# A change to a kernel

A Trainium2 kernel in raw Bass. Each change is traced through the code before it is run; then its result is given, and at the end why.

## The inputs

From the reference program:

~~~python
D_MODEL = 1024
BATCH = 1
SEQ = 256
DEPTH = 2
N_NSA_HEADS = 8
N_NSA_KV = 2
NSA_GROUP = N_NSA_HEADS // N_NSA_KV
N_SB_HEADS = 4
N_FOX_HEADS = 4
HEAD_DIM = D_MODEL // (N_NSA_HEADS + N_SB_HEADS + N_FOX_HEADS)
MIX_WIDTH = (N_NSA_HEADS + N_SB_HEADS + N_FOX_HEADS) * HEAD_DIM
ROPE_DIM = HEAD_DIM // 4
ROPE_THETA = 500000.0
CMP_BLOCK = 32
CMP_STRIDE = 16
CMP_HIDDEN = HEAD_DIM
SEL_BLOCK = 64
SEL_TOPK = 16
WINDOW = 512
Q_BLOCK = 128
SEL_Q_BLOCK = 32
MEM_LEN = 256
N_MEM_HEADS = 4
MEM_HEAD_DIM = 64
D_FF = 2816
CONV_WIDTH = 3
EPS = 1e-6
NSA_Q = N_NSA_HEADS * HEAD_DIM
NSA_KV = N_NSA_KV * HEAD_DIM
NSA_GATES = 3 * N_NSA_HEADS
SB_W = N_SB_HEADS * HEAD_DIM
FOX_W = N_FOX_HEADS * HEAD_DIM
IN_COLS = NSA_Q + 6 * NSA_KV + NSA_GATES + 3 * SB_W + 3 * FOX_W + N_FOX_HEADS
GRID_W = 64
CTX_LEN = 256
N_MIXERS = 2
RET_HEADS = 4
RET_QK_DIM = D_MODEL // RET_HEADS
RET_V_DIM = 2 * D_MODEL // RET_HEADS
RET_CHUNK = 128
DECAY_EXP_FWD = 5.0
DECAY_EXP_BWD = 5.5
def setup_inputs(seed=0):
    out = dict(first_inputs(seed))
    for name, value in second_inputs(seed + 1).items():
        if name != "x":
            out[name + "_2"] = value
    return out
def setup_inputs(seed=0):
    import zlib
    import numpy as np
    out = dict(_drawn_inputs(seed))
    spreads = {}
    factors = {'norm_mix': 3.144,
     'b_forget': 3.522,
     'cmp_pe_k': 8.0,
     'norm_cross': 8.0,
     'norm_mem': 8.0,
     'conv_b': 4.748,
     'norm_mix_2': 3.9,
     'norm_ffn_2': 6.535,
     'final_norm_2': 2.715}
    for name, (base, spread) in spreads.items():
        noise = np.random.default_rng([zlib.crc32(name.encode()), seed]).standard_normal(out[name].shape)
        drawn = base * np.exp(spread * noise) if base else spread * noise
        out[name] = __import__('jax').numpy.asarray(drawn.astype(out[name].dtype))
    for name, factor in factors.items():
        out[name] = (out[name] * factor).astype(out[name].dtype)
    return out
~~~

## The kernel

This version passes the check below. Parts that the changes do not touch are left out, as marked.

~~~python
import numpy as np
from contextlib import ExitStack
import concourse.bass as bass
from concourse import mybir
S = 256
D = 1024
KB = D // 128
DEPTH = 2
DH = 64
D_FF = 2816
FB = D_FF // 128
NC_BLK = 16
# ... lines 13 to 15 left out
EPS = 1e-6
# ... lines 17 to 21 left out
FIRST = ["qkv", "mk", "out", "mq", "mv", "mo", "up", "down"]
# ... lines 23 to 33 left out
def stage_table():
    table, r, p, j = [], 0, 0, 0
    for name, i, n, ada in STAGES:
        steps = n // 2
# ... lines 38 to 45 left out
TABLE, N_STREAM = stage_table()
# ... lines 47 to 55 left out
def _take(n):
    _v[0] += n
    return _v[0] - n
V_MIX = _take(2 * KB)
# ... lines 60 to 66 left out
V_ADAB = _take(2 * 48)
V_MIX2 = _take(2 * KB)
V_FFN2 = _take(2 * KB)
V_CW2 = _take(3 * KB)
V_FINAL = _take(KB)
V_FINAL1 = _take(KB)
NV = _v[0]
# ... lines 74 to 79 stand in the diff
C_NONE = _take(128)
C_MQK = _take(128)
C_MKQ = _take(128)
C_CMP = _take(2 * NC_BLK)
C_BM = _take(8)
C_SUM4 = _take(2 * NC_BLK)
C_SUMG = _take(28)
NCONST = _v[0]
def constants():
# ... lines 89 to 103 left out
        for g in range(2):
            c[:, C_BM + 2 * j + g] = (np.arange(128) // NC_BLK == g * 4 + j) & (np.arange(128) % NC_BLK < N_CMP)
# ... lines 106 to 111 stand in the diff
    ang = inv[:, None] * np.arange(S)[None, :]
    cos, sin = np.ones((64, S)), np.zeros((64, S))
# ... lines 114 to 120 left out
    for half, pos in enumerate((t // 64, t % 64)):
# ... lines 122 to 135 left out
class Chain:
    def __init__(self, eng, sem):
        self.eng, self.sem, self.n, self.i, self.per = eng, sem, 0, None, 0
    def value(self):
        return self.n if self.i is None else self.i * self.per + self.n
    def link(self, ins):
        ins.then_inc(self.sem, 1)
        self.n += 1
        self.eng.wait_ge(self.sem, self.value())
# ... lines 145 to 149 left out
def transformer(nc, xT_d, memT_d, ctxT_d, cond_d, stream_d, vecs_d, const_d, rope1_d, rope2_d, decay_d,
# ... lines 151 to 154 left out
    with ctx:
        def sb(name, shape, dt=F32):
            return ctx.enter_context(nc.sbuf_tensor(name, shape, dt))
        def sem(name):
            return ctx.enter_context(nc.semaphore(name))
# ... lines 160 to 164 left out
        AHs = sb("AH", [128, KB, 2, S + 2], F32R)
        ALs = sb("AL", [128, KB, 2, S + 2], F32R)
        AH, AL = AHs[:, :, :, 0:S], ALs[:, :, :, 0:S]
        scr = sb("scr", [128, 8, S])
        scr1, scr2 = scr[:, 0:4, :], scr[:, 4:8, :]
        rms = sb("rms", [128, S])
        rstd1 = sb("rstd", [128, S + 2])
        rstd = rstd1[:, 0:S]
        rstd_m = sb("rstd_m", [128, S])
        vecs = sb("vecs", [128, NV])
        const = sb("const", [128, NCONST])
# ... lines 176 to 186 left out
        CC = sb("CC", [128, S])
# ... lines 188 to 197 left out
        cvs = sb("cv", [128, 2, S + 2])
        cv = cvs[:, :, 0:S]
        prod = sb("prod", [128, S])
        PcT = prod
        crow = sb("crow", [128, PIECE])
        mod = sb("mod", [128, DEPTH * 48])
        modc = sb("modc", [128, 2 * KB])
        gs = sb("gs", [128, 6, KB])
# ... lines 206 to 208 left out
        def at(name, shape, kb, dt=F32):
            return nc.alloc_sbuf_tensor_at(name, shape, dt, offset=arena_at + kb * 1024)
        P = at("P", [128, 22, S], 0)
        memT = at("memT", [128, KB, S], 48)
        MH = at("MH", [128, KB, S], 0, F32R)
        ML = at("ML", [128, KB, S], 8, F32R)
# ... lines 215 to 224 left out
        us = mk
        Vm = at("Vm", [128, 4, 128], 64)
        swapped = [at("swapped0", [128, 2, S], 66), mq]
# ... lines 228 to 230 left out
        FH = at("FH", [128, FB, S], 0, F32R)
        FL = at("FL", [128, FB, S], 22, F32R)
# ... lines 233 to 238 stand in the diff
        V2L = at("V2L", [128, 4, 512], 48, F32R)
        GL = at("GL", [128, 16, S], 8, F32R)
        GH = at("GH", [128, 16, S], 56, F32R)
        D2 = at("D2", [128, 2, 4 * S], 72)
        rope2 = at("rope2", [128, 4 * S], 56)
        ctxT = at("ctxT", [128, KB, S], 48)
# ... lines 245 to 248 left out
        accs = ctx.enter_context(nc.psum_tensor("accs", [128, 4, 512], F32))
        projs = ctx.enter_context(nc.psum_tensor("projs", [128, 2, 512], F32))
        acc = [accs[:, i, :] for i in range(4)]
        proj = [projs[:, i, :] for i in range(2)]
        ob = [ctx.enter_context(nc.psum_tensor(f"ob{i}", [128, 512], F32)) for i in range(2)]
        misc = ob[1]
# ... lines 255 to 260 stand in the diff
        in_rope1, in_rope2, in_gw, in_w1v, in_w1k, in_w2 = (
            sem(n) for n in ("in_rope1", "in_rope2", "in_gw", "in_w1v", "in_w1k", "in_w2"))
# ... lines 263 to 265 left out
        consumed = sem("consumed")
        wh_ready = sem("wh_ready")
        mm_done = sem("mm_done")
        bank_free = [sem("bank_free0"), sem("bank_free1")]
        sq_ready, sq_used, rms_ready = sem("sq_ready"), sem("sq_used"), sem("rms_ready")
        t_ready, nh_ready, nl_ready = sem("t_ready"), sem("nh_ready"), sem("nl_ready")
        x_ready = sem("x_ready")
# ... lines 273 to 277 left out
        swap_used, cos_done, rope_done = sem("swap_used"), sem("cos_done"), sem("rope_done")
# ... lines 279 to 290 left out
        in_cond, mod_ready, ret_sc, ret_w, ret_o, ret_g, ret_sq, ret_ms, ret_rms, ret_t, ret_h, ret_l = (
            sem(n) for n in ("in_cond", "mod_ready", "ret_sc", "ret_w", "ret_o", "ret_g", "ret_sq", "ret_ms", "ret_rms", "ret_t", "ret_h", "ret_l"))
        y_ready, out_done, ret_v = sem("y_ready"), sem("out_done"), sem("ret_v")
        both_ready = sem("both_ready")
# ... lines 295 to 300 stand in the diff
        ret_wh, ret_wl, ret_vh = sem("ret_wh"), sem("ret_wl"), sem("ret_vh")
        still_ready = sem("still_ready")
# ... lines 303 to 318 left out
        def tiles(un):
            return ((0, 0, 256), (1, 256, 256)) if un["kind"] == "full" else ((0, 0, 128), (1, 128, 256))
# ... lines 321 to 329 stand in the diff
            return scr[:, 4 * (u % 2):4 * (u % 2) + 4, :].rearrange("p (g a) n -> p g (a n)", g=2)
        def mod_of(layer, c):
            return mod[:, 48 * layer + KB * c:48 * layer + KB * c + KB]
        def is_first(step):
            return type(step) is int and step == 0
        def loop(eng, steps, step, chain=None, per=0, peel=0):
            for i in range(peel):
                step(i, False)
            if steps > 1:
                with eng.Fori(peel, steps - 1) as i:
# ... lines 340 to 342 left out
                if chain:
                    chain.leave(steps - 1)
# ... lines 345 to 351 stand in the diff
            sp.dma_start(x[:, 4:8, :], xT_d[:, 4:8, :]).then_inc(in_x2, 16)
            for r in range(RING):
                sp.dma_start(ring[:, r, :], stream_d[r]).then_inc(arrived[r], 16)
                if r == 2:
                    sp.dma_start(vecs[:, V_MIX + KB:], vecs_d[:, V_MIX + KB:]).then_inc(in_vec, 16)
                    sp.dma_start(const[:, early:], const_d[:, early:]).then_inc(in_const, 16)
                if r == 3:
                    sp.dma_start(memT[:], memT_d).then_inc(in_mem, 16)
                if r >= LAG:
                    sp.wait_ge(arrived[r - LAG], 16)
                    sp.sem_inc(loaded, 1)
# ... lines 363 to 383 left out
        def _(act):
# ... lines 385 to 396 left out
            def weights(k, evac=None, per=0, peel=0, before=None, tail=None, after=None, evac_first=False, banks=True, late=None, raw=None):
                st = TABLE[k]
                def step(i, last):
                    if last and raw:
                        split_ahead(TABLE[k + 1]["r0"] + 1)
                        act.wait_ge(mm_done, i * 2 + (st["p0"] + 1))
                        split_both(TABLE[k + 1]["r0"])
                        raw()
                        return
                    if late and is_first(i):
                        late()
                    if late and is_first(i) and not last:
                        for s in range(2):
                            act.wait_ge(mm_done, st["p0"] + s + 1)
                            split(next_piece(st, i, s), s)
                        if evac:
                            evac(0, 0)
                        return
                    for s in range(2):
                        if last and s == 1 and tail:
                            tail()
                        act.wait_ge(mm_done, i * 2 + (st["p0"] + s + 1))
                        if before:
                            before(i, s)
                        if evac and evac_first:
                            evac(i, s)
                        if not last:
                            split(next_piece(st, i, s), s)
                        elif k + 1 < len(TABLE):
                            split(TABLE[k + 1]["r0"] + s, s)
                        if late and evac and s == 0 and type(i) is int and i == 1:
                            evac(0, 1)
                            continue
                        if late and evac and s == 1 and type(i) is int and i == 1:
                            evac(1, 0)
                        if evac and not evac_first:
                            evac(i, s)
                if after:
                    for i in range(st["steps"]):
                        step(i, i + 1 == st["steps"])
                        after(i)
                else:
                    loop(act, st["steps"], step, chain, per, peel)
                if evac and banks:
                    n["q"] += st["steps"]
# ... lines 442 to 444 left out
            def copy_to(dst, scale=1.0):
                def evac(i, s):
                    A(dst(i * 2 + s), proj[s][:, 0:S], ACT.Copy, scale=scale).then_inc(bank_free[s], 1)
# ... lines 448 to 457 left out
            def squares(blocks):
                def go():
                    act.preload_act_table(ACT.Sqrt)
                    for kb in range(KB):
                        x_is(n["x"] + kb // blocks + 1)
                        square(x, n["norm"], kb)
                return go
            def root():
                act.wait_ge(sq_used, 8 * n["norm"] + 8)
                A(rms[:], misc[:, 0:S], ACT.Sqrt, bias=eps, scale=1.0 / D).then_inc(rms_ready, 1)
                n["norm"] += 1
            def raw_high(gain, kb, sel):
                A(high_of(kb, sel), x[:, kb, :], ACT.Copy, scale=gain[:, kb:kb + 1]).then_inc(nh_ready, 1)
            def raw_squares():
                for kb in range(KB):
                    A(scr[:, kb, :], x[:, kb, :], ACT.Square).then_inc(sq_ready, 1)
                act.preload_act_table(ACT.Sqrt)
                act.wait_ge(sq_used, 8 * n["norm"] + 8)
# ... lines 476 to 496 stand in the diff
                A(AH[:, kb, sel, :], scr2[:, kb % 4, :], ACT.Identity,
                  bias=0.0 if shift is None else shift[:, kb:kb + 1]).then_inc(nh_ready, 1)
            def norm(src, shift=None, sel=0, final=False, squared=False, ahead=None, between=None):
                if not squared:
                    for kb in range(KB):
                        square(src, n["norm"], kb)
# ... lines 503 to 570 left out
            for i in range(DEPTH):
                k0 = i * len(FIRST)
                if i == 0:
                    gain = vecs[:, V_MIX:V_MIX + KB]
# ... lines 575 to 693 left out
                def up(step, s):
# ... lines 695 to 703 left out
                    A(cv[:, s, :], us[:, s, :], ACT.Identity, bias=cb, scale=w2).then_inc(tap_ready, 1)
# ... lines 705 to 708 left out
                    if s == 1:
                        act.wait_ge(conv_ready, step * 2 + (n["conv"] + 1))
                        A(cv[:, 0, :], cv[:, 0, :], ACT.Silu).then_inc(silu_ready, 1)
                weights(k0 + 6, up, peel=2, late=raw_root)
                upper(FB - 1, n["pair"] + FB)
                n["pair"] += FB
                n["conv"] += 2 * FB
# ... lines 716 to 723 stand in the diff
                    if s == 0:
                        if is_first(step):
                            act.preload_act_table(ACT.Silu)
                        act.wait_ge(bank_free[0], step + (n["q"] + 2))
                        A(cv[:, 0, :], cv[:, 0, :], ACT.Silu, bias=cvs[:, 0, S:S + 1]).then_inc(silu_ready, 1)
                    else:
                        upper(step, step + (n["pair"] + 1))
                weights(k, swiglu, peel=2, late=raw_root)
                n["pair"] += FB
                if layer == 0:
                    raw_norm(k + 1, gs[:, 2, :], 0, 1, shift=mod_of(1, 0), ready=3)
# ... lines 735 to 763 stand in the diff
            def context(step):
                if step in (0, 1):
# ... lines 766 to 789 stand in the diff
            def decayed_high(h):
                act.wait_ge(ret_w, 2 * h + 2)
                A(W2H[:, h, :, :], scr1, ACT.Copy).then_inc(ret_wh, 1)
            def ret_squares(h):
                act.wait_ge(ret_o, h + 1)
                for b in range(2):
                    A(scr2[:, 2 * b:2 * b + 2, :].rearrange("p a n -> p (a n)"), ob[b][:], ACT.Square).then_inc(ret_sq, 1)
            def ret_root(h):
                act.wait_ge(ret_ms, h + 1)
                A(rms[:], proj[0][:, S:2 * S], ACT.Sqrt, bias=eps, scale=1.0 / (32 * 512)).then_inc(ret_rms, 1)
            def ret_quarters(h):
                act.wait_ge(ret_q, h + 1)
                A(rms[:], proj[0][:, 0:S], ACT.Copy).then_inc(ret_qs, 1)
# ... lines 803 to 856 left out
        def _(dve):
# ... lines 858 to 866 left out
            def bank(step, s):
                return acc[2 + s] if type(step) is int and step == 1 else proj[s]
# ... lines 869 to 891 left out
            def weights(k, evac=None, per=0, peel=False, before=None, gate=None, into_x=False, after=None, raw=None, ahead=None, late=None):
# ... lines 893 to 974 left out
                if evac:
                    n["q"] += st["steps"]
            def lower(step, count):
                dve.wait_ge(fh_ready, count)
                V.tensor_tensor(FL[:, step, :], prod[:], FH[:, step, :].bitcast(F32), ALU.subtract).then_inc(fl2_ready, 1)
            def root(dst=None):
# ... lines 981 to 988 stand in the diff
            def raw_lows(gain, sel, shift=None):
                m = n["split"]
# ... lines 991 to 998 stand in the diff
            def low(m, kb, sel=0, shift=None):
                dve.wait_ge(nh_ready, 8 * m + kb + 1)
                hi = AH[:, kb, sel, :].bitcast(F32)
                if shift is None:
                    V.tensor_tensor(AL[:, kb, sel, :], scr2[:, kb % 4, :], hi, ALU.subtract).then_inc(nl_ready, 1)
                else:
                    V.scalar_tensor_tensor(out=AL[:, kb, sel, :], in0=scr2[:, kb % 4, :], scalar=shift[:, kb:kb + 1],
                                           in1=hi, op0=ALU.add, op1=ALU.subtract).then_inc(nl_ready, 1)
            def norm(src, gain, sel=0, shift=None, final=None):
# ... lines 1008 to 1073 left out
            V.memset(fw[:], 0.0).then_inc(setup_v, 1)
            V.memset(kcmp[:], 0.0).then_inc(setup_v, 1)
            V.memset(rstd1[:, S:S + 2], 1.0).then_inc(setup_v, 1)
# ... lines 1077 to 1082 stand in the diff
                    dve.wait_ge(in_gain, 16)
                    dve.wait_ge(in_x, 16)
                    dve.wait_ge(in_x2, 16)
                    raw_lows(vecs[:, V_MIX:V_MIX + KB], 0)
# ... lines 1087 to 1089 left out
                def sine(part, nb):
                    dve.wait_ge(in_swap[part % 2], 32 * (2 * i + part // 2 + 1))
                    V.tensor_tensor(cv[:, 0:nb, :], swapped[part % 2][:, 0:nb, :],
                                    rope1[:, 1, :].unsqueeze(1).to_broadcast([128, nb, S]), ALU.mult).then_inc(swap_used, 1)
                    dve.wait_ge(swap_used, 4 * i + part + 1)
# ... lines 1095 to 1193 left out
                def up(step, s):
# ... lines 1195 to 1199 left out
                    V.scalar_tensor_tensor(out=cv[:, s, 2:S], in0=us[:, s, 0:S - 2], scalar=vecs[:, bass.ds(j + cw, 1)],
                                           in1=cv[:, s, 2:S], op0=ALU.mult, op1=ALU.add).then_inc(conv_ready, 1)
                    if s == 1:
# ... lines 1203 to 1206 left out
                        V.tensor_tensor(prod[:], cv[:, 0, :], cv[:, 1, :], ALU.mult).then_inc(prod_ready, 1)
                weights(k0 + 6, up, per=2, before=taken, late=root)
# ... lines 1209 to 1211 left out
                n["silu"] += FB
                n["gated"] += FB
# ... lines 1214 to 1248 stand in the diff
                    if s == 1:
                        dve.wait_ge(bank_free[1], step + (n["q"] + 2))
                        dve.wait_ge(silu_ready, step + (n["silu"] + 1))
                        dve.wait_ge(fl2_ready, step + n["gated"])
                        V.scalar_tensor_tensor(out=prod[:], in0=cv[:, 1, :], scalar=cvs[:, 1, S:S + 1], in1=cv[:, 0, :],
                                               op0=ALU.add, op1=ALU.mult).then_inc(prod_ready, 1)
# ... lines 1255 to 1261 left out
                if layer == 0:
                    weights(k + 1, gate=mod_of(layer, 5), into_x=True, raw=(gs[:, 2, :], 0, mod_of(1, 0)), ahead=lambda: modulations(2))
                else:
# ... lines 1265 to 1306 stand in the diff
                if h:
                    dve.wait_ge(ret_wl, h)
                for b in range(2):
                    V.tensor_tensor(scr1[:, 2 * b:2 * b + 2, :].rearrange("p a n -> p (a n)"), proj[b],
                                    D2[:, h % 2, 512 * b:512 * b + 512], ALU.mult).then_inc(ret_w, 1)
            def decayed_low(h):
                dve.wait_ge(ret_wh, h + 1)
                V.tensor_tensor(W2L, scr1, W2H[:, h, :, :].bitcast(F32), ALU.subtract).then_inc(ret_wl, 1)
# ... lines 1315 to 1407 left out
        def _(pool):
# ... lines 1409 to 1419 left out
            for i in range(DEPTH):
                def compressed_rows(which, blk, out):
                    pe0 = V_PE + (2 * i + which) * CMP_L
                    for g in range(2):
                        own = slice(64 * g, 64 * g + 64)
                        src = P[own, blk, :].rearrange("p (n r) -> p r n", r=16)
# ... lines 1426 to 1464 left out
            rot = 0
# ... lines 1466 to 1477 left out
        def _(pe):
            T = nc.tensor
            n = dict(norm=0, split=0, raw=0, q=0, u=0, soft=0, o=0, bank=0)
            def mm(out, lhsT, rhs, start, stop):
                return T.matmul(out, lhsT, rhs, start=start, stop=stop, skip_group_check=True)
            def turn_over(count, bank=ob[0]):
                for _ in range(count):
                    mm(bank[:], still[:, 0:128], still[:], True, True)
# ... lines 1486 to 1489 left out
            def sum_squares(kb, bank=misc):
                pe.wait_ge(sq_ready, 8 * n["norm"] + kb + 1)
                mm(bank[:, 0:S], ones, scr1[:, kb % 4, :], kb == 0, kb == KB - 1).then_inc(sq_used, 1)
            def norm(split=True):
                n["split"] += split
                for kb in range(KB):
# ... lines 1496 to 1506 stand in the diff
                normed = 8 * (n["split"] - 1)
                def step(i, banks=proj, ago=0):
                    for s in range(2):
                        pe.wait_ge(wh_ready, i * 2 + (st["p0"] + s + 1))
                        if banks is proj:
                            pe.wait_ge(bank_free[s], i + (q - ago))
# ... lines 1513 to 1515 left out
                        pe.wait_ge(consumed, piece_place(st, i, s) + 1)
# ... lines 1517 to 1535 left out
                def raw_step():
# ... lines 1537 to 1547 left out
                    else:
                        for kb in range(KB):
                            pe.wait_ge(nh_ready, normed + kb + 1)
                            for s in range(2):
                                mm(proj[s][:, 0:w], upper(0, kb) if s == 0 else WX[:, 128 * kb:128 * kb + 128], hi(kb), kb == 0, False)
                    for kb in range(KB):
# ... lines 1554 to 1567 stand in the diff
                    n["raw"] += 1
                alone = min(3, st["steps"]) if raw else 1 if st["ada"] or fresh else 0
                if raw:
                    raw_step()
                elif fresh:
# ... lines 1573 to 1592 left out
            def add(k, hi, lo, after_first=None, until=None):
                st = TABLE[k]
                def half(t):
# ... lines 1596 to 1648 left out
            def attend(units, before=None, fill=0, between=None, free=None):
# ... lines 1650 to 1681 left out
                def turn(v):
                    u, un = u0 + v, units[v]
                    prob = prob_of(u)
                    if un["kind"] == "stick":
                        pe.wait_ge(cut_ready, sum(w["kind"] == "stick" for w in units[:v + 1]) + n["stick"])
                        for g in range(2):
                            bank, sp = scores_of(u)[:, g, :], prob[:, g, :]
# ... lines 1689 to 1691 left out
                        for g in range(2):
                            bank = scores_of(u)[:, g, :]
# ... lines 1694 to 1705 left out
                def values(v):
                    u, un = u0 + v, units[v]
                    bank = ob[(n["o"]) % 2]
# ... lines 1709 to 1746 left out
            X = lambda buf: (lambda kb: buf[:, kb, 0, :])
# ... lines 1748 to 1750 left out
            for i in range(DEPTH):
                k0 = i * len(FIRST)
# ... lines 1753 to 1878 left out
                pe.wait_ge(bank_free[0], n["q"] + 1)
                pe.wait_ge(bank_free[1], n["q"] + 1)
                attend(units_memory(), between=memory_values)
                pe.wait_ge(ol_ready, n["o"])
                add(k0 + 5, lambda s0, s: AH[:, s0 * 2 + s, 0, :], lambda s0, s: AL[:, s0 * 2 + s, 0, :])
                make(k0 + 6, M(AH), M(AL), raw=True)
                add_gated(k0 + 7, FB * i, FB)
            K = DEPTH * len(FIRST)
# ... lines 1887 to 1907 stand in the diff
                if h == 0:
                    for s in range(2):
                        pe.wait_ge(bank_free[s], n["q"] + 1)
                    pe.wait_ge(rope_done, 4 * DEPTH + 8)
# ... lines 1912 to 1997 left out
    kb, nb = w.shape[0] // 128, w.shape[1] // 128
# ... lines 1999 to 2045 left out
    for at, (name, i, n, per_step) in enumerate(STAGES):
# ... lines 2047 to 2049 left out
        for step in range(st["steps"]):
# ... lines 2051 to 2056 left out
    for at, name in ((V_MIX, "norm_mix"), (V_CROSS, "norm_cross"), (V_MEM, "norm_mem"), (V_FFN, "norm_ffn"),
                     (V_CW, "conv_w"), (V_CB, "conv_b"), (V_ADAB, "ada_b_2"),
                     (V_MIX2, "norm_mix_2"), (V_FFN2, "norm_ffn_2"), (V_CW2, "conv_w_2")):
# ... lines 2060 to 2063 left out
        for which, name in ((0, "cmp_pe_k"), (1, "cmp_pe_v")):
# ... lines 2065 to 2089 left out
~~~

## The check

Each version is built for the chip and then run in the instruction-level simulator with its race detector on. The run must end, and the outputs must be finite and agree with the reference within bounds. A version can fail by a data race, a semaphore race, a deadlock, NaN or inf, wrong values, a read of memory that it has not written, or a refusal by the build. The simulator fills memory that was never written with NaN and refuses most reads of bytes that still belong to an earlier tile.

## Change 1, to the kernel above

~~~diff
--- before.py
+++ after.py
@@ -74,6 +74,7 @@
 _v[0] = 0
 C_ONES = _take(128)
 C_EPS = _take(1)
+C_EPS2 = _take(1)
 C_ID = _take(128)
 C_TRI = _take(128)
 C_NTRI = _take(128)
@@ -106,6 +107,7 @@
     c[:, C_SUM4:C_SUM4 + 2 * NC_BLK] = p % (2 * NC_BLK) == np.arange(2 * NC_BLK)[None, :]
     c[:, C_SUMG:C_SUMG + 28] = p % 32 == np.arange(28)[None, :]
     c[:, C_EPS] = EPS
+    c[:, C_EPS2] = EPS * EPS
     return c
 def rope_first():
     inv = 500000.0 ** (-np.arange(8, dtype=np.float64) / 8)
@@ -233,6 +235,9 @@
         Q2 = at("Q2", [128, 8, S], 0)
         G2 = at("G2", [128, 16, S], 8)
         K2 = at("K2", [128, 8, 2 * S], 24)
+        RH = at("RH", [128, KB, S + 2], 24, F32R)
+        RL = at("RL", [128, KB, S + 2], 33, F32R)
+        g2e = at("g2e", [128, KB, 32], 44)
         W2H = at("W2H", [128, RET_HEADS, 4, S], 24, F32R)
         W2L = WX[:].rearrange("p (a n) -> p a n", a=4)
         V2H = at("V2H", [128, 4, 512], 40, F32R)
@@ -255,6 +260,7 @@
         ident = const[:, C_ID:C_ID + 128]
         ones = const[:, C_ONES:C_ONES + 128]
         eps = const[:, C_EPS:C_EPS + 1]
+        eps2 = const[:, C_EPS2:C_EPS2 + 1]
         in_gain = sem("in_gain")
         in_x, in_x2, in_mem, in_vec, in_ones, in_const, in_ctx = (
             sem(n) for n in ("in_x", "in_x2", "in_mem", "in_vec", "in_ones", "in_const", "in_ctx"))
@@ -295,6 +301,7 @@
         sum_ready, ms_done, gl_ready, gate_sum, conv_ready = (
             sem(n) for n in ("sum_ready", "ms_done", "gl_ready", "gate_sum", "conv_ready"))
         bank_done = sem("bank_done")
+        sq2_used, sum2_ready, ms2_done, q_ready = sem("sq2_used"), sem("sum2_ready"), sem("ms2_done"), sem("q_ready")
         end_sum, end_diag, end_rstd = sem("end_sum"), sem("end_diag"), sem("end_rstd")
         vm_ready = sem("vm_ready")
         ret_q, ret_qs = sem("ret_q"), sem("ret_qs")
@@ -321,9 +328,11 @@
         def scores_of(u):
             return accs[:, 2 - 2 * (u % 2):4 - 2 * (u % 2), :]
         def high_of(kb, sel):
-            return MH[:, kb, :] if sel == 2 else AH[:, kb, sel, :]
+            return MH[:, kb, :] if sel == 2 else RH[:, kb, 0:S] if sel == 3 else AH[:, kb, sel, :]
         def low_of(kb, sel):
-            return ML[:, kb, :] if sel == 2 else AL[:, kb, sel, :]
+            return ML[:, kb, :] if sel == 2 else RL[:, kb, 0:S] if sel == 3 else AL[:, kb, sel, :]
+        def shifts_of(sel):
+            return (RH[:, :, S:S + 2], RL[:, :, S:S + 2]) if sel == 3 else (AHs[:, :, 0, S:S + 2], ALs[:, :, 0, S:S + 2])
         def turned_of(u, un):
             return scores_of(u) if un["kind"] == "full" else projs
         def prob_of(u):
@@ -345,7 +354,7 @@
             step(steps - 1, True)
         @block.sync
         def _(sp):
-            early = C_EPS + 1
+            early = C_EPS2 + 1
             sp.dma_start(const[:, 0:early], const_d[:, 0:early]).then_inc(in_ones, 16)
             sp.dma_start(vecs[:, V_MIX:V_MIX + KB], vecs_d[:, V_MIX:V_MIX + KB]).then_inc(in_gain, 16)
             sp.dma_start(x[:, 0:4, :], xT_d[:, 0:4, :]).then_inc(in_x, 16)
@@ -476,21 +485,24 @@
                 A(rms[:], misc[:, 0:S], ACT.Copy).then_inc(sum_ready, 1)
                 n["norm"] += 1
                 n["split"] += 1
-            def raw_root():
+            def raw_root(guard=eps):
                 act.wait_ge(ms_done, n["raw"] + 1)
-                A(rms[:], misc[:, S:2 * S], ACT.Sqrt, bias=eps, scale=1.0 / (32 * D)).then_inc(rms_ready, 1)
+                A(rms[:], misc[:, S:2 * S], ACT.Sqrt, bias=guard, scale=1.0 / (32 * D)).then_inc(rms_ready, 1)
                 n["raw"] += 1
             def raw_norm(k, gain, sel, blocks, shift=None, ready=None, after=None):
                 def begin():
                     if ready:
                         act.wait_ge(mod_ready, ready)
                     if shift is not None:
-                        A(AHs[:, :, 0, S:S + 2], shift.unsqueeze(2).to_broadcast([128, KB, 2]), ACT.Copy)
+                        A(shifts_of(sel)[0], shift.unsqueeze(2).to_broadcast([128, KB, 2]), ACT.Copy)
                     for kb in range(KB):
                         act.wait_ge(x_ready, n["x"] + kb // blocks + 1)
                         raw_high(gain, kb, sel)
                     n["x"] += KB // blocks
                     raw_squares()
+                    if sel == 3:
+                        act.wait_ge(sq2_used, 8)
+                        A(rstd_m[:], ob[0][:, 0:S], ACT.Copy).then_inc(sum2_ready, 1)
                 weights(k, raw=begin, after=after)
             def high(m, kb, shift=None, sel=0):
                 act.wait_ge(t_ready, 8 * m + kb + 1)
@@ -716,8 +728,7 @@
                 if i == 0:
                     raw_norm(k0 + 7, vecs[:, V_MIX + KB:V_MIX + 2 * KB], 0, 2)
                 else:
-                    weights(k0 + 7, tail=squares(2))
-                    n["x"] += 4
+                    raw_norm(k0 + 7, gs[:, 5, :], 3, 2, shift=mod_of(0, 0), ready=1)
             K = DEPTH * len(FIRST)
             def second_ffn(k, layer):
                 def swiglu(step, s):
@@ -735,29 +746,13 @@
                 else:
                     weights(k + 1, tail=last_squares)
                     n["x"] += 8
-            def gained_square(kb):
-                act.wait_ge(sq_used, 8 * n["norm"] + kb + 5)
-                A(scr1[:, kb % 4, :], x[:, kb, :], ACT.Square, scale=vecs[:, V_FINAL1 + kb:V_FINAL1 + kb + 1]).then_inc(sq_ready, 1)
-            for kb in range(4):
-                gained_square(kb)
-            act.wait_ge(sq_used, 8 * n["norm"] + 8)
-            A(rms[:], misc[:, 0:S], ACT.Sqrt, bias=eps, scale=1.0 / D).then_inc(rms_ready, 1)
-            for kb in range(4, KB):
-                gained_square(kb)
-            n["norm"] += 1
-            act.wait_ge(both_ready, 1)
-            A(rms[:], prod[:], ACT.Sqrt, bias=eps, scale=1.0 / D).then_inc(rms_ready, 1)
-            n["norm"] += 1
-            act.wait_ge(mod_ready, 1)
-            for kb in range(KB):
-                high(n["scaled"], kb, shift=mod_of(0, 0))
-            n["split"] += 1
-            n["scaled"] += 1
-            n["x"] += 8
             def swap(rot, steps):
                 what, h = (Q2, K2)[rot // 4], rot % 4
-                for s in range(2):
-                    act.wait_ge(bank_free[s], n["q"] + steps + 1)
+                if rot < 4:
+                    act.wait_ge(q_ready, 2 * rot + 2)
+                else:
+                    for s in range(2):
+                        act.wait_ge(bank_free[s], n["q"] + steps + 1)
                 act.wait_ge(swap_used, 4 * DEPTH + rot - 1)
                 for dst, src in ((0, 64), (64, 0)):
                     act.dma_start(swapped[rot % 2][dst:dst + 64, :, :], what[src:src + 64, 2 * h:2 * h + 2, 0:S]).then_inc(in_swap[rot % 2], 16)
@@ -766,24 +761,33 @@
                     act.wait_ge(in_ctx, 16)
                     for kb in range(4 * step, 4 * step + 4):
                         square(ctxT, n["norm"], kb)
+                if step == 1:
+                    act.wait_ge(ms2_done, 1)
+                    A(prod[:], ob[0][:, S:2 * S], ACT.Sqrt, bias=eps, scale=1.0 / (32 * D)).then_inc(rms_ready, 1)
                 if step == 3:
                     root()
-                if step in (5, 7):
-                    for kb in range(2 * step - 10, 2 * step - 6):
-                        high(n["scaled"], kb, shift=modc[:, 0:8], sel=1)
+                if 2 <= step <= 5:
+                    for kb in (2 * step - 4, 2 * step - 3):
+                        high(n["scaled"], kb, shift=mod_of(0, 0))
+                if 7 <= step <= 10:
+                    for kb in (2 * step - 14, 2 * step - 13):
+                        high(n["scaled"] + 1, kb, shift=modc[:, 0:8], sel=1)
             def queries(i, s):
-                A(Q2[:, i * 2 + s, :], proj[s][:, 0:S], ACT.Copy).then_inc(bank_free[s], 1)
+                act.wait_ge(bank_free[s], n["q"] + i + 2)
+                A(Q2[:, i * 2 + s, :], cvs[:, s, 0:S], ACT.Identity, bias=cvs[:, s, S:S + 1]).then_inc(q_ready, 1)
                 if s == 0 and i:
                     swap(i - 1, i)
-            weights(K, queries, after=context)
+            weights(K, queries, after=context, late=lambda: raw_root(eps2))
             def gate(i, s):
-                A(G2[:, i * 2 + s, :], proj[s][:, 0:S], ACT.Silu).then_inc(bank_free[s], 1)
+                act.wait_ge(bank_free[s], n["q"] + i + 2)
+                A(G2[:, i * 2 + s, :], cvs[:, s, 0:S], ACT.Silu, bias=cvs[:, s, S:S + 1]).then_inc(q_ready, 1)
                 if s == 0 and i == 0:
                     swap(3, 0)
             act.preload_act_table(ACT.Silu)
             weights(K + 1, gate, after=lambda step: context(4 + step))
-            n["split"] += 1
-            n["scaled"] += 1
+            n["split"] += 2
+            n["scaled"] += 2
+            n["x"] += KB
             def keys(i, s):
                 A(K2[:, i * 2 + s, :], proj[s][:], ACT.Copy, scale=256 ** -0.5).then_inc(bank_free[s], 1)
             weights(K + 2, keys, after=lambda step: swap(4 + step, step + 1))
@@ -981,8 +985,8 @@
                 dve.wait_ge(rms_ready, n["norm"] + 1)
                 chain.link(V.reciprocal((dst or rstd)[:], rms[:]))
                 n["norm"] += 1
-            def scaled(m, src, gain, kb, by):
-                if kb >= 4:
+            def scaled(m, src, gain, kb, by, again=False):
+                if kb >= 4 or again:
                     dve.wait_ge(nl_ready, 8 * m + kb - 3)
                 V.scalar_tensor_tensor(out=scr2[:, kb % 4, :], in0=src[:, kb, :], scalar=gain[:, kb:kb + 1], in1=by[:],
                                        op0=ALU.mult, op1=ALU.mult).then_inc(t_ready, 1)
@@ -991,8 +995,8 @@
                 for kb in range(KB):
                     dve.wait_ge(nh_ready, 8 * m + kb + 1)
                     if kb == 0 and shift is not None:
-                        V.tensor_tensor(ALs[:, :, 0, S:S + 2], shift.unsqueeze(2).to_broadcast([128, KB, 2]),
-                                        AHs[:, :, 0, S:S + 2].bitcast(F32), ALU.subtract)
+                        V.tensor_tensor(shifts_of(sel)[1], shift.unsqueeze(2).to_broadcast([128, KB, 2]),
+                                        shifts_of(sel)[0].bitcast(F32), ALU.subtract)
                     V.scalar_tensor_tensor(out=low_of(kb, sel), in0=x[:, kb, :], scalar=gain[:, kb:kb + 1],
                                            in1=high_of(kb, sel).bitcast(F32), op0=ALU.mult, op1=ALU.subtract).then_inc(nl_ready, 1)
                 n["split"] += 1
@@ -1077,6 +1081,25 @@
             dve.wait_ge(setup_v, 3)
             dve.sem_inc(bank_free[0], 1)
             dve.sem_inc(bank_free[1], 1)
+            def biased(j0, j1):
+                chain.link(V.tensor_tensor(mod[:, j0:j1], mod[:, j0:j1], vecs[:, V_ADAB + j0:V_ADAB + j1], ALU.add))
+            def modulations(part):
+                dve.wait_ge(consumed, TABLE[DEPTH * len(FIRST) + (0, 4, 7)[part]]["r0"])
+                biased((0, 16, 48)[part], (16, 48, 96)[part])
+                scales = [[(0, mod_of(0, 1), V_MIX2), (4, modc[:, 8:16], V_MIX2)],
+                          [(1, mod_of(0, 4), V_FFN2)],
+                          [(2, mod_of(1, 1), V_MIX2 + KB), (3, mod_of(1, 4), V_FFN2 + KB)]][part]
+                for c, scale, gain in scales:
+                    chain.link(V.scalar_tensor_tensor(out=gs[:, c, :], in0=scale, scalar=1.0, in1=vecs[:, gain:gain + KB],
+                                                      op0=ALU.add, op1=ALU.mult))
+                dve.sem_inc(mod_ready, 1)
+            def first_modulations():
+                chain.link(V.tensor_tensor(modc[:], modc[:], vecs[:, V_ADAB:V_ADAB + 16], ALU.add))
+                modulations(0)
+                chain.link(V.tensor_tensor(gs[:, 5, :], gs[:, 0, :], vecs[:, V_FINAL1:V_FINAL1 + KB], ALU.mult))
+                gain = vecs[:, V_FINAL1:V_FINAL1 + KB].unsqueeze(2).to_broadcast([128, KB, 32])
+                chain.link(V.tensor_tensor(g2e[:], gain, gain, ALU.mult))
+                chain.link(V.tensor_scalar(g2e[:], g2e[:], EPS, None, ALU.add))
             for i in range(DEPTH):
                 k0 = i * len(FIRST)
                 if i == 0:
@@ -1214,35 +1237,8 @@
                 if i == 0:
                     weights(k0 + 7, into_x=True, raw=(vecs[:, V_MIX + KB:V_MIX + 2 * KB], 0))
                 else:
-                    weights(k0 + 7, into_x=True)
+                    weights(k0 + 7, into_x=True, raw=(gs[:, 5, :], 3, mod_of(0, 0)), ahead=first_modulations)
             K = DEPTH * len(FIRST)
-            chain.link(V.tensor_tensor(modc[:], modc[:], vecs[:, V_ADAB:V_ADAB + 16], ALU.add))
-            def biased(j0, j1):
-                chain.link(V.tensor_tensor(mod[:, j0:j1], mod[:, j0:j1], vecs[:, V_ADAB + j0:V_ADAB + j1], ALU.add))
-            def modulations(part):
-                dve.wait_ge(consumed, TABLE[K + (0, 4, 7)[part]]["r0"])
-                biased((0, 16, 48)[part], (16, 48, 96)[part])
-                scales = [[(0, mod_of(0, 1), V_MIX2), (4, modc[:, 8:16], V_MIX2)],
-                          [(1, mod_of(0, 4), V_FFN2)],
-                          [(2, mod_of(1, 1), V_MIX2 + KB), (3, mod_of(1, 4), V_FFN2 + KB)]][part]
-                for c, scale, gain in scales:
-                    chain.link(V.scalar_tensor_tensor(out=gs[:, c, :], in0=scale, scalar=1.0, in1=vecs[:, gain:gain + KB],
-                                                      op0=ALU.add, op1=ALU.mult))
-                dve.sem_inc(mod_ready, 1)
-            modulations(0)
-            chain.link(V.tensor_tensor(gs[:, 5, :], gs[:, 0, :], vecs[:, V_FINAL1:V_FINAL1 + KB], ALU.mult))
-            root()
-            chain.link(V.tensor_tensor(rstd_m[:], rstd[:], rstd[:], ALU.mult))
-            dve.wait_ge(sq_used, 8 * n["norm"] + 8)
-            V.tensor_tensor(prod[:], ob[0][:, 0:S], rstd_m[:], ALU.mult).then_inc(both_ready, 1)
-            root(rstd_m)
-            chain.link(V.tensor_tensor(rstd_m[:], rstd_m[:], rstd[:], ALU.mult))
-            for kb in range(KB):
-                scaled(n["split"], x, gs[:, 5, :], kb, rstd_m)
-                if kb:
-                    low(n["split"], kb - 1, shift=mod_of(0, 0))
-            low(n["split"], KB - 1, shift=mod_of(0, 0))
-            n["split"] += 1
             def second_ffn(k, layer):
                 def product(step, s):
                     V.tensor_tensor(cvs[:, s, :], bank(step, s)[:, 0:S + 2], rstd1[:], ALU.mult).then_inc(bank_free[s], 1)
@@ -1265,42 +1261,64 @@
                     weights(k + 1, gate=mod_of(layer, 5), into_x=True)
             def sine(rot):
                 dve.wait_ge(in_swap[rot % 2], 32 * 2 * DEPTH + 32 * (rot // 2 + 1))
-                V.tensor_tensor(cv[:], swapped[rot % 2][:], rope2[:, 2 * S:4 * S].rearrange("p (a n) -> p a n", a=2), ALU.mult).then_inc(swap_used, 1)
+                V.tensor_tensor(us[:], swapped[rot % 2][:], rope2[:, 2 * S:4 * S].rearrange("p (a n) -> p a n", a=2), ALU.mult).then_inc(swap_used, 1)
                 dve.wait_ge(swap_used, 4 * DEPTH + rot + 1)
             def turned_by(rot):
                 what, h = (Q2, K2)[rot // 4], rot % 4
                 dve.wait_ge(cos_done, 4 * DEPTH + rot + 1)
-                V.tensor_tensor(what[:, 2 * h:2 * h + 2, 0:S], what[:, 2 * h:2 * h + 2, 0:S], cv[:], ALU.add).then_inc(rope_done, 1)
+                V.tensor_tensor(what[:, 2 * h:2 * h + 2, 0:S], what[:, 2 * h:2 * h + 2, 0:S], us[:], ALU.add).then_inc(rope_done, 1)
                 dve.wait_ge(rope_done, 4 * DEPTH + rot + 1)
             def context(step):
                 if step == 0:
                     dve.wait_ge(in_rope2, 16)
-                    for kb in range(KB):
-                        V.scalar_tensor_tensor(out=x[:, kb, :], in0=x[:, kb, :], scalar=vecs[:, V_FINAL1 + kb:V_FINAL1 + kb + 1], in1=rstd[:],
-                                               op0=ALU.mult, op1=ALU.mult).then_inc(x_ready, 1)
-                    n["x"] += KB
+                    dve.wait_ge(sq2_used, 8)
                 if 3 <= step <= 6:
                     turned_by(step - 3)
                 if 2 <= step <= 5:
                     sine(step - 2)
-                if step == 3:
+                if 3 <= step <= 6:
+                    for kb in (2 * step - 6, 2 * step - 5):
+                        low(n["split"], kb, shift=mod_of(0, 0))
+                if step == 1:
+                    dve.wait_ge(rms_ready, n["norm"] + 1)
+                    chain.link(V.reciprocal(CC[:], prod[:]))
+                    n["norm"] += 1
+                if 1 <= step <= 4:
+                    for kb in (2 * step - 2, 2 * step - 1):
+                        scaled(n["split"], x, gs[:, 5, :], kb, rstd)
+                if step == 5:
                     root(rstd_m)
                     dve.wait_ge(in_ctx, 16)
-                if step in (6, 8):
-                    for kb in range(2 * step - 12, 2 * step - 8):
-                        low(n["split"], kb, sel=1, shift=modc[:, 0:8])
-                if step in (4, 6):
-                    for kb in range(2 * step - 8, 2 * step - 4):
-                        scaled(n["split"], ctxT, gs[:, 4, :], kb, rstd_m)
-            weights(K, after=context)
-            weights(K + 1, after=lambda step: context(4 + step))
-            n["split"] += 1
+                if 8 <= step <= 11:
+                    for kb in (2 * step - 16, 2 * step - 15):
+                        low(n["split"] + 1, kb, sel=1, shift=modc[:, 0:8])
+                if 6 <= step <= 9:
+                    for kb in (2 * step - 12, 2 * step - 11):
+                        scaled(n["split"] + 1, ctxT, gs[:, 4, :], kb, rstd_m, again=True)
+                if 7 <= step <= 10:
+                    for kb in (2 * step - 14, 2 * step - 13):
+                        V.scalar_tensor_tensor(out=x[:, kb, :], in0=x[:, kb, :], scalar=vecs[:, V_FINAL1 + kb:V_FINAL1 + kb + 1], in1=CC[:],
+                                               op0=ALU.mult, op1=ALU.mult).then_inc(x_ready, 1)
+                    n["x"] += 2
+            def raw_evac(stage):
+                def evac(i, s):
+                    j = (0, 8)[stage] + 2 * i + s
+                    if j >= 2:
+                        dve.wait_ge(q_ready, j - 1)
+                    source = bank(i, s) if stage == 0 else proj[s]
+                    V.tensor_tensor(cvs[:, s, :], source[:, 0:S + 2], rstd1[:], ALU.mult).then_inc(bank_free[s], 1)
+                return evac
+            weights(K, before=raw_evac(0), after=context, late=root)
+            n["q"] += 4
+            weights(K + 1, before=raw_evac(1), after=lambda step: context(4 + step))
+            n["q"] += 8
+            n["split"] += 2
             def keys(step):
                 if step >= 1:
                     sine(step + 3)
                     turned_by(step + 3)
             weights(K + 2, after=keys)
-            n["q"] += 4 + 8 + 4
+            n["q"] += 4
             def decayed(h):
                 dve.wait_ge(ret_sc, h + 1)
                 dve.wait_ge(in_decay[h % 2], 16 * (h // 2 + 1))
@@ -1496,11 +1514,15 @@
                     sum_squares(kb)
                 turn_over(14)
                 n["norm"] += 1
-            def summed(half):
+            def summed(half, gains=None):
                 pe.wait_ge(sq_ready, 8 * n["norm"] + 4 * half + 4)
                 for c in range(4):
-                    mm(misc[32 * c:32 * c + 32, 0:S], ones[:, 0:32], scr[:, 4 * half + c, :], half == 0, half == 1).then_inc(sq_used, 1)
-            def make(k, hi, lo, w=S, fresh=False, after=None, raw=False):
+                    by = ones[:, 0:32] if gains is None else gains[:, 4 * half + c, :]
+                    mm(misc[32 * c:32 * c + 32, 0:S], by, scr[:, 4 * half + c, :], half == 0, half == 1).then_inc(sq_used, 1)
+                if gains is not None:
+                    for c in range(4):
+                        mm(ob[0][32 * c:32 * c + 32, 0:S], ones[:, 0:32], scr[:, 4 * half + c, :], half == 0, half == 1).then_inc(sq2_used, 1)
+            def make(k, hi, lo, w=S, fresh=False, after=None, raw=False, gains=None):
                 st = TABLE[k]
                 q = n["q"] + 1
                 n["split"] += raw
@@ -1554,14 +1576,17 @@
                         pe.wait_ge(nl_ready, normed + kb + 1)
                         for s in range(2):
                             mm(proj[s][:, 0:w], upper(0, kb) if s == 0 else WX[:, 128 * kb:128 * kb + 128], lo(kb), False, False)
-                    summed(0)
-                    summed(1)
+                    summed(0, gains)
+                    summed(1, gains)
                     for s in range(2):
                         pe.wait_ge(consumed, piece_place(st, 0, s) + 1)
                         for kb in range(KB):
                             if s == 0 and kb == 5:
                                 pe.wait_ge(sum_ready, n["raw"] + 1)
                                 mm(misc[:, S:2 * S], ones, rms[:], True, True).then_inc(ms_done, 1)
+                            if gains is not None and s == 1 and kb == 5:
+                                pe.wait_ge(sum2_ready, 1)
+                                mm(ob[0][:, S:2 * S], ones, rstd_m[:], True, True).then_inc(ms2_done, 1)
                             ins = mm(proj[s][:, 0:w], lower(s, kb), hi(kb), False, kb == KB - 1)
                         ins.then_inc(mm_done, 1)
                     n["norm"] += 1
@@ -1887,21 +1912,16 @@
             def second_ffn(k, gated):
                 make(k, XS(AHs), XS(ALs), S + 2, raw=True)
                 add_gated(k + 1, gated - FB, FB)
-            for bank in (misc, ob[0]):
-                for kb in range(KB):
-                    sum_squares(kb, bank)
-                n["norm"] += 1
-            n["split"] += 1
-            turn_over(18, acc[3])
             def context(step):
                 if step in (1, 2):
                     for kb in range(4 * step - 4, 4 * step):
                         sum_squares(kb)
                 if step == 2:
                     n["norm"] += 1
-            make(K, X(AH), X(AL), fresh=True, after=context)
-            make(K + 1, X(AH), X(AL), after=lambda step: context(4 + step))
-            n["split"] += 1
+            RX = lambda buf: (lambda kb: buf[:, kb, :])
+            make(K, RX(RH), RX(RL), S + 2, raw=True, after=context, gains=g2e)
+            make(K + 1, RX(RH), RX(RL), S + 2, after=lambda step: context(4 + step))
+            n["split"] += 2
             pe.wait_ge(nl_ready, 8 * n["split"])
             make(K + 2, XM(AH), XM(AL), 2 * S)
             def ret_scores(h):
~~~

### Trace

1. Hunks in order.
- Constants: `C_EPS2` is added after `C_EPS`, filled with EPS², and `early` becomes `C_EPS2 + 1`.
- Arena: `RH` at 24, `RL` at 33, `g2e` at 44.
- Semaphores: `sq2_used`, `sum2_ready`, `ms2_done`, `q_ready`.
- `high_of`, `low_of` and `shifts_of` gain sel 3.
- ACT: `raw_root(guard)`; `raw_norm` copies `ob[0]` to `rstd_m`. The layer-1 down stage uses `raw_norm(..., gs[:, 5, :], 3, 2, ...)`. The final squares go. `queries` and `gate` read `cvs`. `context` is respread.
- DVE: `scaled(again)`, `first_modulations` moved into `ahead`, `sine` in `us`, `raw_evac`, `CC` as a reciprocal.
- PE: `summed(gains)`, a second sum in `ob[0]`, and `make(K, ..., S + 2, raw=True)`.

2. Is the algebra right? The old chain was r1 = 1/sqrt(m+eps), then r2 over x·r1·g. The product is 1/sqrt(mean(x²g²) + eps·m + eps²), that is, mean(x²(g²+eps)) + eps². `g2e` is g²+EPS, and `guard=eps2` with scale 1/(32·D) supplies the rest. Each quadrant holds 32 copies, and the all-ones matmul adds them, hence the 32. `gs[:, 5, :]` carries the other gains. The plain sum in `ob[0]` gives `prod`, and `CC` is its reciprocal for the x update. The values agree.

3. Arena bytes. `RH` is 8·258·4 = 8256 B, 24 to 32.06 KiB; `RL` runs 33 to 41.06; `g2e` is 1 KiB, 44 to 45. `FL` covers 22 to 44, so `RH` lies on FL[2..10] and `RL` on FL[11..19]. Can the last down matmuls still read those? ACT runs `act.wait_ge(mm_done, i * 2 + (st["p0"] + 1))` before `raw()`, and the pieces left then concern the last blocks, with FL[21] at 43 to 44. The shift columns, written before any `x_ready`, lie on already-read blocks too. The body of `add` is left out, but the addresses miss the tail.

4. `K2` at 24 to 40 covers `RH`/`RL`, which K+1 reads. `keys` writes after `mm_done` of K+2; the Trainium skill's TensorE page has matmuls complete in program order, so K+1's reads are over. `Q2` and `G2` start at 0 and 8, written only after stage K matmuls.

5. Is `gs[:, 5, :]` ready for ACT? `modulations(0)` issues `dve.sem_inc(mod_ready, 1)` before gs 5 and `g2e` are computed. ACT's first use of the mod release is the shift copy, and `mod` is already chained. `raw_high` then waits `x_ready, n["x"] + kb // blocks + 1`, which DVE raises in the same weights call. The call point of `ahead` is left out; `ahead=lambda: modulations(2)` serves gs 2 in the same shape. PE reads `g2e` after `nl_ready`, later still on DVE. The first line on `modc` precedes the consumed wait; its producer is left out, so that stays unseen.

6. Second sum. `summed` issues 4+4 increments of `sq2_used`, and ACT waits 8, so the count meets. PE waits `sum2_ready` at s=1, kb=5, writes `ob[0][:, S:2 * S]`, and raises `ms2_done`. ACT posted `sum2_ready` without needing that piece, so there is no cycle. A first matmul clears bits only, and the 0:S group is closed and read. `scr` reuse: ACT squares ctxT after sq2_used 8; DVE's scr2 write follows `dve.wait_ge(sq2_used, 8)` in context 0.

7. `cvs` handshake. DVE entry j waits `q_ready >= j - 1`, so entry j-2 was read. ACT waits `bank_free >= n["q"] + i + 2`; with one initial release this is after DVE's step i. With `late`, ACT does evac(0,0) in trip 0, evac(0,1), (1,0), (1,1) in trip 1. DVE j=2 needs q_ready 1, met in trip 0; j=3 needs 2, met after ACT sees step 1's first `mm_done`. Last, j=23 needs 22. Stage totals 4, 8, 4 match on both engines.

8. Does anything read Q2 on the old meaning of `bank_free`? `swap` now waits `q_ready, 2 * rot + 2`: rot 0 needs entries 0 and 1, rot 3 needs 8. `swap(3, 0)` runs at gate 0. Pool's rotation waits are left out; it overwrites the rows that the DMA reads, so a wait on `in_swap` would order it, but the line is not printed.

9. Spread context counts. DVE scales kb 0,1 at step 1 through 6,7 at step 4; ACT highs run at 2 to 5 and lows at 3 to 6. Step 3 lows 0,1 come before scaled 4,5, which wait nl 8m+1 and 8m+2. Context half: scaled at 6 to 9 with `again=True`; kb 0 waits 8(m+1)-3, the low of kb 4, issued at step 5. Highs run 7 to 10, lows 8 to 11, the last being step 11 of 12.

10. Can context stall? ACT context 1 needs PE's sum of kb 0..3 (context 1), fed by ACT context 0. PE context 2 needs ACT context 1. DVE context 1 waits `rms_ready` from ACT context 1, which needs DVE's step-1 evacuations, already issued. The chain is acyclic. `rms_ready` is raised by raw_root, `prod`, `root`: three, and DVE counts three. nh/nl rise by 24, and PE's split by 1+2.

11. `rstd_m`, `prod` and `rms`: `rstd_m` is read by PE before `ms2_done`; DVE rewrites it at step 5 behind `rms_ready`. ACT rewrites `rms` at step 3 after `bank_free` releases that follow DVE's reciprocal. x is rewritten at 7 to 10, after `scaled` finished on the same engine at step 4.

12. `us` replaces `cv` in `sine`. Its address is left out. It is live in the FFN, so it lies outside `FH` and `FL`. If it shares 44 with `g2e`, PE's g2e reads precede `mm_done` and thus `sine(0)` at step 2. The use at rot 7 against `V2H` is unseen.

13. Operands: RH is F32R with N = 258, inside a 512 bank, and the bias is `[P, 1]` from `cvs`. `rstd1` keeps its 1.0 columns since the reciprocal writes 0:S only. `eps2` is inside the early transfer. All legal.

14. Weighing: no printed fault was found. Leftover risks are unseen lines: the Pool waits, the `modc` producer, the address of `us`, and filler matmuls into `ob[0]`. The riskiest new access is ACT's write of `RH` over `FL`, closed by the `mm_done` wait before `raw()`. The forecast is a pass.

Verdict before the run: it passes the check (chance of passing: 70 in 100).

### Result

The version passed the check. It also gave the right result on a Trainium2 chip.

## Why change 1 passed

A near version failed with a data race:

~~~text
RaceCondition: Single-core race (core 0)
READ(x) without proper synchronization with prior op WRITE(x) which is DVE instruction #1214, but this READ is only synchronized with DVE instructions through #1212.
Prior Instruction I-4653 : DVE TensorScalarPtr wait:S[bank_done]>=25 out=[dt.float32@x_set:[[2048, 128], [1, 256]]] in=[dt.float32@accs_set:[[2048, 128], [1, 256]], dt.float32@mod_set+16:[[96, 128], [1, 1]], dt.float32@x_set:[[2048, 128], [1, 256]]] op0=AluOpType.mult reverse0=False op1=AluOpType.add reverse1=False apply_transpose=False is_tensor_scalar_addr=False is_scalar_tensor_tensor=True is_tensor_tensor_scan=False negate_second_output=False  update:S[x_ready]++1
[cut]
~~~

From that version to this one:

~~~diff
--- before.py
+++ after.py
@@ -788,4 +788,5 @@
             n["split"] += 2
             n["scaled"] += 2
+            n["x"] += KB
             def keys(i, s):
                 A(K2[:, i * 2 + s, :], proj[s][:], ACT.Copy, scale=256 ** -0.5).then_inc(bank_free[s], 1)
@@ -1094,4 +1095,5 @@
                 dve.sem_inc(mod_ready, 1)
             def first_modulations():
+                chain.link(V.tensor_tensor(modc[:], modc[:], vecs[:, V_ADAB:V_ADAB + 16], ALU.add))
                 modulations(0)
                 chain.link(V.tensor_tensor(gs[:, 5, :], gs[:, 0, :], vecs[:, V_FINAL1:V_FINAL1 + KB], ALU.mult))
@@ -1238,5 +1240,4 @@
                     weights(k0 + 7, into_x=True, raw=(gs[:, 5, :], 3, mod_of(0, 0)), ahead=first_modulations)
             K = DEPTH * len(FIRST)
-            chain.link(V.tensor_tensor(modc[:], modc[:], vecs[:, V_ADAB:V_ADAB + 16], ALU.add))
             def second_ffn(k, layer):
                 def product(step, s):
~~~

The easiest break was the ACT count of `x_ready`. The removed ACT block ended with `n["x"] += 8`. The DVE still signals eight rewrites of x, now spread over context steps 7 to 10, two per step (`.then_inc(x_ready, 1)` with `n["x"] += 2`). ACT must therefore count eight signals it does not itself wait for at that point; `n["x"] += KB` after stage K+1 does so, with KB = 8. With `n["x"] += KB // blocks` = 4 in `raw_norm`, ACT's total is again the old 4 + 8.

The near version lacked that line. A later wait such as `act.wait_ge(x_ready, n["x"] + kb // blocks + 1)` then asks for eight too few and is met by older signals. The message fits: the unsynchronised prior write is a DVE gated addition into x, reading `accs` and `mod` at 16 (`mod_of(0, 2)`), which raises `x_ready`. The reader is not named; likely it is ACT's raw read of x. The rule, that a wait on a running count such as `x_ready` must count every increment up to the one it depends on, comes from the code, and the message shows the breach.

The other added line biases `modc` before `modulations(0)` builds `gs[:, 4, :]` from it. In the near version the bias came after that use; the values it gave are not shown.

The trace in hindsight. No step decided it on the real ground: step 1 says "The final squares go" without the `n["x"] += 8` that went with them, and no later step compares ACT's `n["x"]` with the DVE's signals. The rest of the counting, as in steps 7, 9 and 10, recounts correctly.

Step 4 is false in "written only after stage K matmuls": `queries` writes `Q2` step by step inside stage K. This is harmless, since `Q2` covers 0 to 8 and `RH` starts at 24. Its "covers `RH`/`RL`" is also too wide: `K2` ends at 40, while `RL` runs to 41.06 by step 3's own count; the order it argues for does not depend on this.

Step 3 (order of the last down pieces), step 8 (Pool's waits) and step 12 (address of `us`) rested on left-out lines. The simulator pass settles them for the simulator; the chip's right result is separate evidence. Step 5 left `modc`'s producer unseen.

To carry over. When a change removes or moves code that advances a per-engine count of semaphore signals, add up the signals and the count on both engines up to the next wait on that semaphore, even where the waits themselves are gone.
